# A change to a kernel

A Trainium2 kernel in raw Bass. Each change is traced through the code before it is run; then its result is given, and at the end why.

## The inputs

From the reference program:

~~~python
D_MODEL = 1024
BATCH = 1
SEQ = 512
DEPTH = 2
DEC_BATCH = 1
DEC_SEQ = 64
PAST_LEN = 256
CHUNK = 64
EPS = 1e-6
ROPE_THETA = 10000.0
D_FF = 2816
NEG = -1e30
MLP_CHUNK = 128
A_GROUPS = 4
A_GDIM = 64
A_WIDTH = A_GROUPS * A_GDIM
B_HEADS = 8
B_KV_HEADS = 2
B_HEAD_DIM = 64
B_GROUP = B_HEADS // B_KV_HEADS
B_Q = B_HEADS * B_HEAD_DIM
B_KV = B_KV_HEADS * B_HEAD_DIM
WINDOW = 128
C_HEADS = 4
C_Q_LORA = 384
C_KV_LORA = 128
C_NOPE = 64
C_ROPE = 32
C_V = 64
MLA_Q_BLOCK = 128
SPLIT_SIZES = (A_WIDTH, A_WIDTH, B_Q, B_KV, B_KV, C_Q_LORA, C_KV_LORA, C_ROPE)
D_IN = sum(SPLIT_SIZES)
D_MIX = A_WIDTH + B_Q + C_HEADS * C_V
kernel_name = "hymba_chunk_stream_encoder_step"
_drawn_inputs = setup_inputs
def setup_inputs(seed: int = 0) -> dict:
    key = jax.random.key(seed)
    ks = iter(jax.random.split(key, 32))
    def nrm(shape, scale):
        return jax.random.normal(next(ks), shape, jnp.float32) * scale
    def gain(shape):
        return 1.0 + nrm(shape, 0.02)
    swa_c = min(WINDOW, PAST_LEN)
    return {
        "x_prompt": nrm((BATCH, SEQ, D_MODEL), 1.0),
        "x_sample": nrm((DEC_BATCH, DEC_SEQ, D_MODEL), 1.0),
        "cache_swa_k": nrm((DEPTH, DEC_BATCH, swa_c, B_KV_HEADS, B_HEAD_DIM), 1.0),
        "cache_swa_v": nrm((DEPTH, DEC_BATCH, swa_c, B_KV_HEADS, B_HEAD_DIM), 1.0),
        "cache_mla_ckv": nrm((DEPTH, DEC_BATCH, PAST_LEN, C_KV_LORA), 1.0),
        "cache_mla_kpe": nrm((DEPTH, DEC_BATCH, PAST_LEN, C_ROPE), 1.0),
        "norm_ffn1": gain((DEPTH, D_MODEL)),
        "w1_gate": nrm((DEPTH, D_MODEL, D_FF), D_MODEL ** -0.5),
        "w1_up": nrm((DEPTH, D_MODEL, D_FF), D_MODEL ** -0.5),
        "w1_down": nrm((DEPTH, D_FF, D_MODEL), D_FF ** -0.5),
        "norm_mix": gain((DEPTH, D_MODEL)),
        "w_in": nrm((DEPTH, D_MODEL, D_IN), D_MODEL ** -0.5),
        "cm_w_s": nrm((DEPTH, A_GROUPS, MLP_CHUNK, MLP_CHUNK), MLP_CHUNK ** -0.5),
        "cm_b": 1.0 + nrm((DEPTH, A_GROUPS, MLP_CHUNK), 0.1),
        "swa_sink": nrm((DEPTH, B_HEADS), 0.5),
        "mla_norm_q": gain((DEPTH, C_Q_LORA)),
        "mla_w_uq": nrm((DEPTH, C_Q_LORA, C_HEADS * (C_NOPE + C_ROPE)), C_Q_LORA ** -0.5),
        "mla_w_uk": nrm((DEPTH, C_HEADS, C_KV_LORA, C_NOPE), C_KV_LORA ** -0.5),
        "mla_w_uv": nrm((DEPTH, C_HEADS, C_KV_LORA, C_V), C_KV_LORA ** -0.5),
        "mla_norm_kv": gain((DEPTH, C_KV_LORA)),
        "w_out": nrm((DEPTH, D_MIX, D_MODEL), D_MIX ** -0.5),
        "norm_ffn2": gain((DEPTH, D_MODEL)),
        "w2_gate": nrm((DEPTH, D_MODEL, D_FF), D_MODEL ** -0.5),
        "w2_up": nrm((DEPTH, D_MODEL, D_FF), D_MODEL ** -0.5),
        "w2_down": nrm((DEPTH, D_FF, D_MODEL), D_FF ** -0.5),
        "norm_final": gain((D_MODEL,)),
    }
def setup_inputs(seed=0):
    import zlib
    import numpy as np
    out = dict(_drawn_inputs(seed))
    spreads = {}
    factors = {'norm_ffn1': 4.591,
     'swa_sink': 64.0,
     'mla_norm_q': 8.0,
     'mla_norm_kv': 2.875,
     'norm_ffn2': 5.832,
     'norm_final': 7.832,
     'cache_swa_k': 4.142,
     'cache_swa_v': 3.46,
     'cache_mla_ckv': 6.667,
     'cache_mla_kpe': 8.0,
     'cm_b': 4.206}
    for name, (base, spread) in spreads.items():
        noise = np.random.default_rng([zlib.crc32(name.encode()), seed]).standard_normal(out[name].shape)
        drawn = base * np.exp(spread * noise) if base else spread * noise
        out[name] = __import__('jax').numpy.asarray(drawn.astype(out[name].dtype))
    for name, factor in factors.items():
        out[name] = (out[name] * factor).astype(out[name].dtype)
    return out
~~~

## The kernel

This version passes the check below. Parts that the changes do not touch are left out, as marked.

~~~python
from contextlib import ExitStack
import concourse.bass as bass
import numpy as np
from concourse import mybir
F32 = mybir.dt.float32
F32R = mybir.dt.float32r
ACT = mybir.ActivationFunctionType
ALU = mybir.AluOpType
AX_X = mybir.AxisListType.X
P = 128
D_MODEL, D_FF, DEPTH = 1024, 2816, 2
SEQ, DEC = 512, 64
NT = SEQ + DEC
HALF = NT // 2
KD = D_MODEL // P
# ... lines 16 to 30 left out
TILES = [(t * P, min(P, NT - t * P)) for t in range(5)]
# ... lines 32 to 44 left out
KP = KD // 2
PHASE = 7 * SETS
A11, A12, S1, S2, S3, S4, A22 = range(7)
B11, B21, B22, T1, T2, T3, T4 = range(7)
ALONE, FIRST, SECOND, THIRD = range(4)
# ... lines 50 to 52 left out
PRODUCTS = {A11: (B11, ALONE, None), A12: (B21, FIRST, 0), S1: (T1, SECOND, 0), S2: (T2, FIRST, 1),
            S3: (T3, SECOND, 1), S4: (B22, THIRD, 0), A22: (T4, THIRD, 1)}
C11, C12, C21, C22, U2, U4, U3, P1 = range(8)
def is_plain(layer, w):
    return w == 1 or layer == 0
def plain_before(layer, w):
    return layer + w
def set_number(layer, w, i, b):
    return layer * (2 * SETS) + (w * SETS + b) + 2 * i
# ... lines 62 to 89 left out
MIX = [t.partition("@")[0] for t in PLAN]
# ... lines 91 to 96 left out
    t0, nq = TILES[i]
# ... lines 98 to 101 left out
    t0, nq = TILES[i]
# ... lines 103 to 139 left out
for slots in (SLOT_ENDS, SLOT_STARTS):
    order = [slots[s] for s in MIX if s in slots]
# ... lines 142 to 205 left out
G_FFN1, G_MIX, G_FFN2, G_Q, G_KV = 0, 24, 40, 56, 62
N_GAINS = 64
def build(nc, a, outs):
    ctx = ExitStack()
    with ctx:
# ... lines 211 to 214 left out
        U = NT * 4
# ... lines 216 to 228 left out
        rms = sb("rms", [P, NT])
        sq_sum = sb("sq_sum", [P, NT])
        sq_tmp = sb("sq_tmp", [P, NT])
        ident = sb("ident", [P, P])
        root_tok = sb("root_tok", [P, 5])
        rot64 = sb("rot64", [P, P])
        rep32 = sb("rep32", [C_ROPE, P])
        mean_d = sb("mean_d", [P, P])
        gains = sb("gains", [P, N_GAINS])
        eps = sb("eps", [P, 1])
# ... lines 239 to 260 left out
        set_raw = [at("set_raw0", [P, KP, 2, 2 * P], F32, raw0), at("set_raw1", [P, KP, 2, 2 * P], F32, act0 + 40 * U)]
        ch = at("chunk_high", [P, 8, KP, P], F32R, high0)
        cl = at("chunk_low", [P, 8, KP, P], F32R, low0)
# ... lines 264 to 324 left out
        x_tok = at("x_tok", [P, 5, D_MODEL], F32, act0)
        g_rows = at("gain_rows", [N_GAINS, P], F32, act0 + 5 * D_MODEL * 4)
        y_tok = at("y_tok", [P, 5, D_MODEL], F32, act0)
        ps = [ctx.enter_context(nc.psum_tensor(f"pair{p}", [P, 2, 512], F32)) for p in range(4)]
        def halves(p):
            return ps[p][:, :, 0:HALF]
        def two(t):
            return t.rearrange("p (a n) -> p a n", a=2)
        def flat(p):
            return ps[p][:, :, :].rearrange("p a n -> p (a n)")
        def sem(name):
            return ctx.enter_context(nc.semaphore(name))
        waits_passed = sem("waits_passed")
# ... lines 338 to 344 stand in the diff
        sq_made, sq_added = sem("sq_made"), sem("sq_added")
        sum_done, root_done, rms_ready = sem("sum_done"), sem("root_done"), sem("rms_ready")
        g_scaled, silu_done, prod_ready = sem("g_scaled"), sem("silu_done"), sem("prod_ready")
        set_in = [sem(f"set_in{b}") for b in range(2)]
        chunk_high, chunk_sum, chunk_used = sem("chunk_high"), sem("chunk_sum"), sem("chunk_used")
        low_by_dve, low_by_pool = sem("low_by_dve"), sem("low_by_pool")
        left_made, out_made = sem("left_made"), sem("out_made")
        b12_high, b12_ready = sem("b12_high"), sem("b12_ready")
        t_even, t_odd, t_sum = sem("t_even"), sem("t_odd"), sem("t_sum")
        t_high = [sem(f"t_high{n}") for n in range(4)]
        t_ready = [sem(f"t_ready{n}") for n in range(7)]
        fh_ready, f_ready = sem("hidden_high_ready"), sem("hidden_ready")
        c_part_done = sem("c_part_done")
        cleared = sem("sq_sum_cleared")
# ... lines 359 to 367 stand in the diff
            eng.wait_ge(slot_used, layer * SLOTS + ahead + (RING + s + 1))
        def pe_did(eng, layer, name):
            if name in SLOT_ENDS:
# ... lines 371 to 380 left out
        N_MIX_IN = MIX_IN_FIRST + 16 * 3
        N_STORES = 9
        block = ctx.enter_context(nc.Block())
# ... lines 384 to 389 stand in the diff
                sp.dma_start(g_rows[row:row + src.shape[0], :], src).then_inc(gain_rows_in, 16)
            sp.dma_start(g_rows[2 * KD:3 * KD, :], a["norm_final"].rearrange("(m p) -> m p", p=P)).then_inc(gain_rows_in, 16)
            sp.dma_start(mean_d[:, :], a["const"][3]).then_inc(consts_in, 16)
            sp.dma_start(rot64[:, :], a["const"][1]).then_inc(consts_in, 16)
            sp.dma_start(rep32[:, :], a["const"][4, 0:C_ROPE]).then_inc(consts_in, 16)
            def into(s, layer, ahead, pairs):
                sp.wait_ge(low_ready, layer * SLOTS + ahead + (s + 1))
                stand_alone(sp)
                assert len(pairs) == slot_dmas(s)
                for dst, src in pairs:
                    sp.dma_start(dst, src).then_inc(raw_loaded[s % RAW], 16)
            def tiles(s, n, k0=0):
                return raw[s % RAW][:, k0 * P:(k0 + n) * P].rearrange("p (k c) -> p k c", c=P)
            def gate_up(layer, w, w_up, w_gate):
                def load(i, b):
                    cols = slice(i * 2 * P, (i + 1) * 2 * P) if isinstance(i, int) else bass.ds(i * (2 * P), 2 * P)
                    src = (w_up, w_gate)[b][layer].rearrange("(k p) n -> p k n", p=P)[:, :, cols]
                    stand_alone(sp)
# ... lines 408 to 419 stand in the diff
                load(0, 1)
                for b in range(2):
                    if is_plain(layer, w):
                        sp.wait_ge(low_by_pool, 2 * set_number(layer, w, 0, b) + 2)
                    else:
                        sp.wait_ge(low_by_dve, 5 * set_number(layer, w, 0, b) + 5)
                        sp.wait_ge(low_by_pool, 2 * set_number(layer, w, 0, b) + 2)
                    load(1, b)
                with sp.Fori(2, MP) as i:
                    for b in range(2):
                        sp.wait_ge(low_by_dve, 5 * set_number(layer, w, i, b) - 5)
                        sp.wait_ge(low_by_pool, 2 * set_number(layer, w, i, b) - 2)
                        load(i, b)
                sp.wait_ge(low_by_dve, 5 * set_number(layer, w, MP - 1, 1))
                sp.wait_ge(low_by_pool, 2 * set_number(layer, w, MP - 1, 1))
# ... lines 435 to 534 left out
            for t, (t0, n) in enumerate(TILES):
                sp.wait_ge(y_left, t + 1)
                sp.wait_ge(y_right, t + 1)
                dst = outs[0][0, t0:t0 + n, :] if t < 4 else outs[1][0]
                sp.dma_start(dst, y_tok[0:n, t, :]).then_inc(y_stored, 16)
            sp.wait_ge(mix_stored, 16 * N_STORES * DEPTH)
            sp.wait_ge(y_stored, 16 * len(TILES))
        @block.gpsimd
        def _(pool):
            pool.sem_inc(low_ready, RAW)
            low_of = lambda r, n: dict(out=wl[r % RING][:, 0:n], in0=raw[r % RAW][:, 0:n],
                                       in1=wh[r % RING][:, 0:n].bitcast(F32), op=ALU.subtract)
            def low(layer, s, ahead):
                pool.wait_ge(high_ready, layer * SLOTS + ahead + (s + 1))
                nc.gpsimd.tensor_tensor(**low_of(s, slot_size(s))).then_inc(low_ready, 1)
            def chunk_lows(q, b):
                for j in (A11, A12):
# ... lines 552 to 559 stand in the diff
                    nc.gpsimd.tensor_tensor(out=cl[:, js], in0=src, in1=ch[:, js].bitcast(F32), op=ALU.subtract).then_inc(low_by_pool, 1)
# ... lines 561 to 567 stand in the diff
                pool.wait_ge(low_ready, layer * SLOTS + (d + RAW + RING))
                for s in range(RING, 3 * KD):
                    low(layer, d + s, 0)
            for layer in range(DEPTH):
# ... lines 572 to 576 left out
        def _(act):
            def high(layer, s, ahead=0):
# ... lines 579 to 581 left out
                nc.scalar.activation(wh[s % RING][:, 0:n], raw[s % RAW][:, 0:n], ACT.Copy).then_inc(high_ready, 1)
# ... lines 583 to 595 left out
            def even(ph, p, count, gain_col):
# ... lines 597 to 599 left out
                nc.scalar.activation(tr[p // 2][:, p % 2, 0, B11, :], tf[p // 2][:, p % 2, 1, B11, :], ACT.Copy).then_inc(t_high[0], 1)
            def even_combined(ph, p):
                act.wait_ge(t_sum, ph * (4 * KP) + (4 * p + 1))
                nc.scalar.activation(tr[p // 2][:, p % 2, 0, T1, :], tf[p // 2][:, p % 2, 1, T1, :], ACT.Copy).then_inc(t_high[2], 1)
            def odd(ph, p, count, gain_col):
                act.wait_ge(h_ready, count + (2 * p + 2))
                nc.scalar.activation(tf[p // 2][:, p % 2, 1, B21:T1, :], two(h[:, 2 * p + 1, :]), ACT.Copy, scale=gain_at(gain_col + 2 * p + 1)).then_inc(t_odd, 1)
                act.wait_ge(t_odd, ph * KP + (p + 1))
                nc.scalar.activation(tr[p // 2][:, p % 2, 0, B21:T1, :], tf[p // 2][:, p % 2, 1, B21:T1, :], ACT.Copy).then_inc(t_high[1], 1)
            def combined(ph, p):
                act.wait_ge(t_sum, ph * (4 * KP) + (4 * p + 4))
                nc.scalar.activation(tr[p // 2][:, p % 2, 0, T2:, :], tf[p // 2][:, p % 2, 1, T2:, :], ACT.Copy).then_inc(t_high[3], 1)
            def chunk(q, b, j):
                if j in (A11, A12, A22):
                    act.wait_ge(set_in[b], 8 * q + (16 - 8 * b))
                    src = set_raw[b][:, :, int(j != A11), P:] if j == A22 else set_raw[b][:, :, int(j != A11), 0:P]
                else:
                    act.wait_ge(chunk_sum, 4 * q + (j - S1 + 1))
# ... lines 618 to 627 stand in the diff
                    c = 2 * i + (ph * KF + n)
                    act.wait_ge(g_scaled, c + 1)
                    g = acc[1][:, 2 * n:2 * n + 2, :]
                    nc.scalar.activation(g, g, ACT.Silu).then_inc(silu_done, 1)
                def during(i, b):
                    q = set_number(layer, w, i, b)
                    opens = isinstance(i, int) and i == 0
                    last = isinstance(i, int) and i == MP - 1 and b == 1
# ... lines 636 to 641 left out
                    nc.scalar.activation(acc[b][:, P1, :], ps[ALONE][:, b, 0:HALF], ACT.Copy).then_inc(left_made, 1)
# ... lines 643 to 658 left out
                    if b == 0 and not opens:
                        silu(i - 1, 0)
                        silu(i - 1, 1)
                    done(A12)
                    chunk(q + 1, 1 - b, A12)
                    if opens and b == 0:
# ... lines 665 to 672 stand in the diff
                                (lambda r: slot_done(act, layer, CC - 2 + r)) if w else (lambda r: None))
                    during(1, 0)
                    during(1, 1)
# ... lines 676 to 678 left out
                with act.Fori(2 if is_plain(layer, w) else 1, MP - 1) as i:
# ... lines 680 to 683 left out
            def split_hidden(ph, k):
                act.wait_ge(prod_ready, ph * KF + (k + 1))
                stand_alone(act)
                nc.scalar.activation(fh[:, k, :], hid[:, k, :], ACT.Copy).then_inc(fh_ready, 1)
# ... lines 688 to 700 left out
            def down_to_gate_up(layer):
                count, ph, gain_col = updates(layer, 2), 2 * layer + 2, layer * KD + (G_FFN1 + KD)
# ... lines 703 to 739 left out
            def opening(ph, q, count, gain_col, ahead, free):
                for p in range(KP):
                    act.wait_ge(h_ready, count + (2 * p + 1))
                    for half, (dst, signal) in enumerate(((tr[p // 2][:, p % 2, 0, B11, :], t_high[0]), (b12[:, p, 0, :], b12_high))):
                        nc.scalar.activation(dst, h[:, 2 * p, half * HALF:(half + 1) * HALF], ACT.Copy, scale=gain_at(gain_col + 2 * p)).then_inc(signal, 1)
                    ahead(2 * p)
                    act.wait_ge(h_ready, count + (2 * p + 2))
                    nc.scalar.activation(tr[p // 2][:, p % 2, 0, B21:T1, :], two(h[:, 2 * p + 1, :]), ACT.Copy, scale=gain_at(gain_col + 2 * p + 1)).then_inc(t_high[1], 1)
                    ahead(2 * p + 1)
                    if p in (1, 2):
                        free(p - 1)
                        plain_chunks(q, 0, p - 1)
                for m in range(KD):
                    square(m, count)
# ... lines 754 to 786 left out
            def mixing(layer):
# ... lines 788 to 800 left out
                for step in MIX:
# ... lines 802 to 813 left out
                    if kind == "z":
# ... lines 815 to 818 left out
                        else:
                            c = int(arg[2:])
                            dst = sq_tmp if c == 0 else sq_sum
# ... lines 822 to 835 left out
                    elif kind == "sumq":
                        dve_did(act, layer, "sumx.1")
                        for n, (src, width) in enumerate(((squares_tok, C_KV), (ps[p][:, 0, 0:5], C_Q))):
                            emit(nc.scalar.activation(roots[:, 5 * n:5 * n + 4], src[:, 0:4], ACT.Sqrt, bias=eps[:, 0:1],
                                                      scale=D_MODEL / width), f"{step}.{2 * n}")
                            emit(nc.scalar.activation(roots[0:DEC, 5 * n + 4:5 * n + 5], src[0:DEC, 4:5], ACT.Sqrt, bias=eps[0:DEC, 0:1],
                                                      scale=D_MODEL / width), f"{step}.{2 * n + 1}")
# ... lines 843 to 862 left out
                    elif kind == "ql":
                        pair, half = arg // 2, arg % 2
                        copy(qlT[:, 2 * pair:2 * pair + 2, half * HALF:(half + 1) * HALF], halves(p), f"{step}.0")
                    elif kind == "S":
                        i, jj, t0, nq, keys = swa_unit(arg)
                        W = sum(n for _, n in keys)
                        first = len(vector_ops(step)) - 7
# ... lines 870 to 875 left out
                    elif kind == "MS":
                        i, pair, t0, nq, keys = mla_unit(arg)
# ... lines 878 to 883 left out
                    elif kind in ("T", "MT"):
                        i, _, t0, nq, keys = (swa_unit if kind == "T" else mla_unit)(arg)
                        dst = probsT[buffer_of(step)]
# ... lines 887 to 890 left out
                        else:
                            full = len(keys) - 1
                            src = flat(p)[:, 0:full * w].rearrange("p (k c) -> p k c", k=full)[:, :, 0:used]
                            copy(dst[:, 0:full * w].rearrange("p (k c) -> p k c", k=full)[:, :, 0:used], src, f"{step}.0")
                            copy(dst[0:DEC, full * w:full * w + used], flat(p)[0:DEC, full * w:full * w + used], f"{step}.1")
                    elif kind == "O":
                        i, jj, t0, nq, keys = swa_unit(arg)
                        copy(mh[:, 2 + 2 * jj:4 + 2 * jj, t0:t0 + nq], ps[p][:, 0, 0:2 * nq].rearrange("p (j n) -> p j n", j=2), f"{step}.0")
                    elif kind == "vc":
                        if arg == 0:
                            copy(vc_tok[:, 0:4, :], flat(p).rearrange("p (t c) -> p t c", t=4), "vc:0.0")
                        else:
                            copy(vc_tok[:, 4:6, :], ps[p][:, 0, :].rearrange("p (t c) -> p t c", t=2), "vc:1.0")
                            copy(vc_tok[0:DEC, 6, :], ps[p][0:DEC, 1, 0:C_HEADS * C_V], "vc:1.1")
                    elif kind == "MO":
# ... lines 906 to 923 stand in the diff
            act.wait_ge(const_made, 3)
            opening(0, 0, 0, 0, ahead_of_first, lambda r: None)
            for layer in range(DEPTH):
# ... lines 927 to 930 left out
                opening(2 * layer + 1, set_number(layer, 1, 0, 0), updates(layer, 1), layer * KD + G_FFN2,
# ... lines 932 to 934 left out
            act.wait_ge(sum_done, 4 * DEPTH + 1)
            nc.scalar.activation(root_tok[:, 0:4], ps[3][:, 0, 0:4], ACT.Sqrt, bias=eps[:, 0:1]).then_inc(root_done, 1)
            nc.scalar.activation(root_tok[0:DEC, 4:5], ps[3][0:DEC, 0, 4:5], ACT.Sqrt, bias=eps[0:DEC, 0:1]).then_inc(root_done, 1)
            act.wait_ge(y_scale, 1)
            for t, (t0, n) in enumerate(TILES):
                act.wait_ge(y_done, t + 1)
                nc.scalar.activation(y_tok[0:n, t, 0:512], ps[t % 4][0:n, 0, :], ACT.Copy, scale=root_tok[0:n, t:t + 1]).then_inc(y_left, 1)
        @block.tensor
        def _(pe):
# ... lines 944 to 965 left out
            def gate_up(layer, w, x_count):
                ph = 2 * layer + w
                def one_set(i, b):
                    q = set_number(layer, w, i, b)
                    opens = isinstance(i, int) and i == 0
                    first = opens and b == 0
                    after_plain = isinstance(i, int) and i == 1 and b == 0
                    for j in range(7):
                        t, pair, half = PRODUCTS[j]
                        if j in (A11, A12):
                            pe.wait_ge(low_by_pool, 2 * q + {A11: 1, A12: 2}[j])
                        else:
                            pe.wait_ge(low_by_dve, 5 * q + {S1: 1, S2: 2, S3: 3, S4: 4, A22: 5}[j])
                        if opens and (b == 0 and j in (A11, A12, S1, S4)):
# ... lines 980 to 985 stand in the diff
                            pe.wait_ge(root_done, 2 * ph + 2)
                        if not first and j in (A12, S1, S4):
                            pe.wait_ge(out_made, 4 * q - 4 + {A12: 1, S1: 3, S4: 4}[j])
                        out = ps[pair][:, b if pair == ALONE else half, 0:HALF]
                        for p in range(KP):
                            if first or after_plain:
                                pe.wait_ge(t_ready[B21 if t == B22 else t], ph * KP + (p + 1))
                            for n, (c, x) in enumerate(((ch, 0), (ch, 1), (cl, 0))):
# ... lines 994 to 1025 stand in the diff
                    pe.wait_ge(sq_made, x_count + KD)
                    pe.wait_ge(h_ready, x_count + KD)
                    for n, src in enumerate(squares):
                        for half in range(2):
                            mm = nc.tensor.matmul(ps[3][:, half, 0:HALF], mean_d[:, :], src[:, half * HALF:(half + 1) * HALF],
                                                  start=n == 0, stop=n == KD - 1)
                    mm.then_inc(sum_done, 2)
# ... lines 1033 to 1070 left out
            def mixing(layer):
                s = ZIN
                for step in MIX:
# ... lines 1074 to 1105 left out
                    elif kind == "rkv":
                        for t, (t0, n) in enumerate(TILES):
                            dst = ps[p][:, 0, t * P:(t + 1) * P] if t < 4 else ps[p][:, 1, 0:n]
# ... lines 1109 to 1131 left out
                    elif kind in ("tv", "tckv", "tkpe", "tva"):
# ... lines 1133 to 1135 left out
                        for t, (t0, n) in enumerate(TILES):
                            dst = ps[p][0:n, 0, t * rows:(t + 1) * rows] if t < 4 else ps[p][0:n, 1, 0:rows]
# ... lines 1138 to 1141 left out
                    elif kind == "a":
                        for t, (_, n) in enumerate(TILES):
                            for g in (2 * arg, 2 * arg + 1):
                                r = 64 * (g % 2)
                                c = slice(g * A_GDIM, (g + 1) * A_GDIM)
                                dst = ps[p][r:r + 64, 0, t * P:(t + 1) * P] if t < 4 else ps[p][r:r + 64, 1, 0:n]
# ... lines 1148 to 1153 left out
                    elif kind == "ql":
                        pair, half = arg // 2, arg % 2
# ... lines 1156 to 1159 left out
                    elif kind == "S":
                        i, jj, t0, nq, keys = swa_unit(arg)
# ... lines 1162 to 1170 left out
                    elif kind == "MS":
                        i, pair, t0, nq, keys = mla_unit(arg)
# ... lines 1173 to 1183 left out
                    elif kind in ("T", "MT"):
                        i, _, t0, nq, keys = (swa_unit if kind == "T" else mla_unit)(arg)
# ... lines 1186 to 1192 left out
                    elif kind == "O":
                        i, jj, t0, nq, keys = swa_unit(arg)
# ... lines 1195 to 1206 left out
                    elif kind == "MO":
                        i, pair, t0, nq, keys = mla_unit(arg)
# ... lines 1209 to 1220 left out
            def c_part(layer):
                for m in range(KD):
# ... lines 1223 to 1229 left out
                        dve_did(pe, layer, max((f"MO:{n}.0" for n in range(UNITS)), key=DVE_STEPS.index))
                    if m >= 4:
                        pe.wait_ge(h_ready, updates(layer, 1) + (m - 3))
# ... lines 1233 to 1238 stand in the diff
                    pe.wait_ge(gain_rows_in, 6 * 16)
                    nc.tensor.transpose(ps[3][:, 1, 0:N_GAINS], g_rows[:, :], ident[0:N_GAINS, 0:N_GAINS]).then_inc(gains_T, 1)
                if m == 3:
                    pe.wait_ge(gains_ready, 1)
# ... lines 1243 to 1250 stand in the diff
            pe.wait_ge(consts_in, 3 * 16)
            for layer in range(DEPTH):
                gate_up(layer, 0, updates(layer, -1))
# ... lines 1254 to 1260 left out
            def y_chunk(t, m):
                t0, n = TILES[t]
                dst = ps[t % 4][0:n, m // 4, (m % 4) * P:(m % 4 + 1) * P]
                return nc.tensor.matmul(dst, h[:, m, t0:t0 + n], diag[:, m, :], start=True, stop=True)
            for t in range(3):
                pe.wait_ge(h_ready, last - 3 + t)
                if t == 0:
                    pe.wait_ge(h_ready, last - 1)
# ... lines 1269 to 1287 left out
        def _(dve):
# ... lines 1289 to 1315 left out
            def make_rms(roots, count):
                dve.wait_ge(root_done, 2 * roots + 2)
                nc.vector.reciprocal(rms[:, :], rms[:, :]).then_inc(rms_ready, 1)
                dve.wait_ge(rms_ready, count + 1)
            def block(b, k, m):
                return set_raw[b][:, :, k, m * P:(m + 1) * P]
            def combine(q, b, j):
                dve.wait_ge(set_in[b], 8 * q + (16 - 8 * b))
                if j == S1:
                    ins = nc.vector.tensor_tensor(cf[:, S1], block(b, 0, 1), block(b, 1, 1), ALU.add)
                elif j == S2:
                    dve.wait_ge(chunk_sum, 4 * q + 1)
                    ins = nc.vector.tensor_tensor(cf[:, S2], cf[:, S1], block(b, 0, 0), ALU.subtract)
                elif j == S3:
                    ins = nc.vector.tensor_tensor(cf[:, S3], block(b, 0, 1), block(b, 0, 0), ALU.subtract)
                else:
                    dve.wait_ge(chunk_sum, 4 * q + 2)
                    ins = nc.vector.tensor_tensor(cf[:, S4], block(b, 1, 0), cf[:, S2], ALU.subtract)
# ... lines 1334 to 1357 left out
            def t_low(ph, p, t):
                part = slice(t, t + (2 if t == B21 else 1))
# ... lines 1360 to 1367 left out
            def gate_up(layer, w, base_slot):
# ... lines 1369 to 1391 left out
                def during(i, b):
                    q = set_number(layer, w, i, b)
                    opens = isinstance(i, int) and i == 0
                    first = opens and b == 0
# ... lines 1396 to 1411 left out
                    else:
                        done(S1)
                        combine(q + 1, 1 - b, S1)
# ... lines 1415 to 1421 stand in the diff
                        dve.wait_ge(out_made, 4 * q - 4)
                    first_sums(q, b)
                    if not last:
                        combine(q + 1, 1 - b, S2)
                        chunk_low(q + 1, 1 - b, S1)
# ... lines 1427 to 1453 left out
                def plain_tiles():
                    q, gain_col, count = set_number(layer, w, 0, 0), layer * KD + (G_FFN1, G_FFN2)[w], updates(layer, (-1, 1)[w])
# ... lines 1456 to 1470 left out
                    for n in range(2):
                        dve.wait_ge(chunk_used, 7 * q + (10, 14)[n])
                        nc.vector.tensor_tensor(acc[1][:, 2 * n:2 * n + 2, :], halves(2 + n), two(rms[:, :]), ALU.mult).then_inc(g_scaled, 1)
                        if n == 0:
                            combine(q + 2, 0, S3)
                            combine(q + 2, 0, S4)
                            chunk_low(q + 2, 0, S2)
                            chunk_low(q + 2, 0, S3)
                            chunk_low(q + 2, 0, S4)
                        else:
                            chunk_low(q + 2, 0, A22)
                if is_plain(layer, w):
                    plain_tiles()
                    during(1, 0)
                    during(1, 1)
# ... lines 1486 to 1491 stand in the diff
                during(MP - 1, 0)
                during(MP - 1, 1)
            def low_for_pool(layer, s):
                dve.wait_ge(high_ready, layer * SLOTS + (s + 1))
                n = slot_size(s)
                nc.vector.tensor_tensor(wl[s % RING][:, 0:n], raw[s % RAW][:, 0:n], wh[s % RING][:, 0:n].bitcast(F32), ALU.subtract).then_inc(low_ready, 1)
# ... lines 1498 to 1502 left out
            def hidden_low(ph, k):
                dve.wait_ge(prod_ready, ph * KF + (k + 1))
                dve.wait_ge(fh_ready, ph * KF + (DOWN_ORDER.index(k) + 1))
                nc.vector.tensor_tensor(fl[:, k, :], hid[:, k, :], fh[:, k, :].bitcast(F32), ALU.subtract).then_inc(f_ready, 1)
# ... lines 1507 to 1514 left out
            def down_to_gate_up(layer):
                count, ph, gain_col = updates(layer, 2), 2 * layer + 2, layer * KD + (G_FFN1 + KD)
# ... lines 1517 to 1519 left out
                for m in range(KD):
# ... lines 1521 to 1547 left out
                    if m == KD - 1 and more:
# ... lines 1549 to 1553 left out
                        combine(q, 0, S4)
# ... lines 1555 to 1557 left out
                        chunk_low(q, 0, S4)
                        t_low(ph, 3, T4)
                        chunk_low(q, 0, A22)
                    add_square(count + m, 2 * KD * layer + KD + m)
# ... lines 1562 to 1568 stand in the diff
                def lows(m):
                    p, g, n = m // 2, m // 4, m // 2 % 2
                    if m % 2:
                        dve.wait_ge(t_high[1], ph * KP + (p + 1))
                        low(tr[g][:, n, 1, B21:T1, :], two(h[:, m, :]), m, tr[g][:, n, 0, B21:T1, :], t_ready[B21])
                    else:
                        dve.wait_ge(t_high[0], ph * KP + (p + 1))
                        low(tr[g][:, n, 1, B11, :], h[:, m, 0:HALF], m, tr[g][:, n, 0, B11, :], t_ready[B11])
                        dve.wait_ge(b12_high, b12_before * KP + (p + 1))
                        low(b12[:, p, 1, :], h[:, m, HALF:], m, b12[:, p, 0, :], b12_ready)
                for m in range(KD):
# ... lines 1580 to 1585 stand in the diff
                def emit(ins, name):
                    assert DVE_STEPS[emitted[0]] == name, (DVE_STEPS[emitted[0]], name)
                    emitted[0] += 1
                    ins.then_inc(dve_step, 1)
# ... lines 1590 to 1599 left out
                for step in MIX:
# ... lines 1601 to 1609 left out
                    if kind == "z":
# ... lines 1611 to 1614 left out
                        dst = {"k": zs[0], "v": vT, "q0": zs[1], "q1": zs[0], "q2": zs[1], "q3": zs[0], "va0": zs[1],
# ... lines 1616 to 1650 left out
                    elif kind == "rot":
                        src = {"k": zs[0], "q0": zs[1], "q1": zs[0], "q2": zs[1], "q3": zs[0], "kpe": kpe_rep, "qp": zs[1]}[arg]
                        dst = {"k": kT, "q0": qT[0], "q1": qT[1], "q2": qT[2], "q3": qT[3], "kpe": kpeT, "qp": qpT}[arg]
# ... lines 1654 to 1680 left out
                    elif kind in ("S", "MS"):
                        swa = kind == "S"
                        i, jj, t0, nq, keys = (swa_unit if swa else mla_unit)(arg)
# ... lines 1684 to 1725 left out
                    elif kind == "O":
                        i, jj, t0, nq, keys = swa_unit(arg)
                        js = slice(2 + 2 * jj, 4 + 2 * jj)
                        adid(f"{step}.0")
                        emit(nc.vector.tensor_tensor(ml[:, js, t0:t0 + nq], ps[p][:, 0, 0:2 * nq].rearrange("p (j n) -> p j n", j=2),
                                                     mh[:, js, t0:t0 + nq].bitcast(F32), ALU.subtract), names[0])
                    elif kind == "MO":
                        i, pair, t0, nq, keys = mla_unit(arg)
                        adid(f"{step}.0")
                        emit(nc.vector.tensor_tensor(ml[:, 6 + pair, t0:t0 + nq], ps[p][:, 0, 0:nq],
                                                     mh[:, 6 + pair, t0:t0 + nq].bitcast(F32), ALU.subtract), names[0])
# ... lines 1737 to 1739 left out
            nc.vector.memset(eps[:, :], EPS).then_inc(const_made, 1)
            nc.vector.memset(sq_sum[:, :], 0.0).then_inc(const_made, 1)
            nc.vector.memset(root_tok[:, :], 1.0).then_inc(const_made, 1)
# ... lines 1743 to 1752 stand in the diff
                mixing(layer)
                clear_sum(3 * layer + 1)
                def mixed(m):
                    if m == 0:
                        dve_did(dve, layer, DVE_STEPS[-1])
                    if m % 4 == 3:
                        slot_done(dve, layer, CC + m // 4)
# ... lines 1760 to 1766 stand in the diff
            nc.vector.reciprocal(root_tok[:, :], root_tok[:, :]).then_inc(y_scale, 1)
            dve.wait_ge(y_scale, 1)
            for t, (t0, n) in enumerate(TILES):
                dve.wait_ge(y_done, t + 1)
                nc.vector.tensor_scalar(y_tok[0:n, t, 512:1024], ps[t % 4][0:n, 1, :], root_tok[0:n, t:t + 1], None, ALU.mult).then_inc(y_right, 1)
_INS = ["x_prompt", "x_sample", "cache_swa_k", "cache_swa_v", "cache_mla_ckv", "cache_mla_kpe",
# ... lines 1773 to 1775 left out
_OUTS = [(1, SEQ, D_MODEL), (1, DEC, D_MODEL),
         (DEPTH, 1, WINDOW, B_KV_HEADS, B_DIM), (DEPTH, 1, WINDOW, B_KV_HEADS, B_DIM),
         (DEPTH, 1, SEQ, C_KV), (DEPTH, 1, SEQ, C_ROPE),
         (DEPTH, 1, DEC, B_KV_HEADS, B_DIM), (DEPTH, 1, DEC, B_KV_HEADS, B_DIM),
         (DEPTH, 1, DEC, C_KV), (DEPTH, 1, DEC, C_ROPE), (DEPTH, 1, DEC, A_WIDTH)]
def matrices():
    out = np.zeros((5, P, P), np.float32)
    out[0] = np.eye(P)
    for n, d in ((1, B_DIM), (2, C_ROPE)):
        for m in range(P):
            first = m % d < d // 2
# ... lines 1787 to 1790 left out
def rope_tables():
    pos = np.concatenate([np.arange(SEQ), PAST + np.arange(DEC)]).astype(np.float32)
    out = []
    for d in (B_DIM, C_ROPE):
        half = d // 2
# ... lines 1796 to 1800 left out
def kernel(**inputs):
# ... lines 1802 to 1813 left out
    outs = [nc.dram_tensor(f"out_{i}_dram", shape, _mybir.dt.float32, kind="ExternalOutput").ap()
# ... lines 1815 to 1818 left out
~~~

## The check

Each version is built for the chip and then run in the instruction-level simulator with its race detector on. The run must end, and the outputs must be finite and agree with the reference within bounds. A version can fail by a data race, a semaphore race, a deadlock, NaN or inf, wrong values, a read of memory that it has not written, or a refusal by the build. The simulator fills memory that was never written with NaN and refuses most reads of bytes that still belong to an earlier tile.

## Change 1, to the kernel above

~~~diff
--- before.py
+++ after.py
@@ -338,7 +338,8 @@
         raw_loaded = [sem(f"raw_loaded{r}") for r in range(RAW)]
         high_ready, low_ready, slot_used = sem("high_ready"), sem("low_ready"), sem("slot_used")
         ident_in, consts_in, gain_rows_in = sem("ident_in"), sem("consts_in"), sem("gain_rows_in")
-        x_in = [sem(f"x_in{f}") for f in range(2)]
+        x_in = [sem(f"x_in{f}") for f in range(4)]
+        x_sample_in = sem("x_sample_in")
         const_made, gains_T, gains_ready = sem("const_made"), sem("gains_transposed"), sem("gains_ready")
         xT_done = sem("xT_done")
         h_ready, xh_ready, x_ready = sem("h_ready"), sem("xh_ready"), sem("x_ready")
@@ -359,9 +360,10 @@
         pe_step, act_step, dve_step = sem("pe_step"), sem("act_step"), sem("dve_step")
         mix_in, table_in, mix_stored = sem("mix_in"), sem("table_in"), sem("mix_stored")
         y_done, y_stored, y_scale = sem("y_done"), sem("y_stored"), sem("y_scale")
+        spread_made, rms_spread, scale_made = sem("spread_made"), sem("rms_spread"), sem("scale_made")
         diag_made, out_scaled = sem("diag_made"), sem("out_scaled")
         y_left, y_right = sem("y_left"), sem("y_right")
-        h_part = sem("h_sample_part")
+        h_by_act, first_low = sem("h_by_act"), sem("first_low")
         def stand_alone(eng):
             eng.sem_inc(waits_passed, 1)
         def slot_done(eng, layer, s, ahead=0):
@@ -384,6 +386,7 @@
         @block.sync
         def _(sp):
             sp.dma_start(ident[:, :], a["const"][0]).then_inc(ident_in, 16)
+            sp.dma_start(x_tok[0:DEC, 4, :], a["x_sample"][0]).then_inc(x_sample_in, 16)
             for row, name in ((0, "norm_ffn1"), (G_MIX, "norm_mix"), (G_FFN2, "norm_ffn2"),
                               (G_Q, "mla_norm_q"), (G_KV, "mla_norm_kv")):
                 src = a[name].rearrange("l (m p) -> (l m) p", p=P)
@@ -408,12 +411,12 @@
                     sp.dma_start(set_raw[b][:, :, :, :].rearrange("p q e c -> p (q e) c"), src).then_inc(set_in[b], 16)
                 sp.wait_ge(low_ready, layer * SLOTS + ((F1D, F2D)[w] + RAW))
                 if layer == 0 and w == 0:
-                    sp.wait_ge(x_in[0], 32)
+                    sp.wait_ge(x_in[2], 16)
                 load(0, 0)
                 if w == 0:
                     sp.wait_ge(slot_used, layer * SLOTS + RING)
                     if layer == 0:
-                        sp.wait_ge(xT_done, KD)
+                        sp.wait_ge(x_in[3], 16)
                 else:
                     sp.wait_ge(h_ready, updates(layer, 1) + 1)
                     sp.wait_ge(mix_stored, (layer + 1) * (16 * N_STORES))
@@ -552,8 +555,13 @@
                     pool.wait_ge(chunk_high, 7 * q + (j + 1))
                     nc.gpsimd.tensor_tensor(out=cl[:, j], in0=set_raw[b][:, :, int(j == A12), 0:P], in1=ch[:, j].bitcast(F32),
                                             op=ALU.subtract).then_inc(low_by_pool, 1)
-            def plain_lows(q, b):
+            def plain_lows(layer, w, b):
+                q = set_number(layer, w, 0, b)
                 for n in range(2):
+                    if b == 0 and n == 0:
+                        pool.wait_ge(first_low, layer + w + 1)
+                        pool.sem_inc(low_by_pool, 1)
+                        continue
                     pool.wait_ge(chunk_high, 7 * q + (3, 7)[n])
                     js = slice(4 * b + 2 * n, 4 * b + 2 * n + 2)
                     src = set_raw[b][:, :, :, n * P:(n + 1) * P].rearrange("p q e c -> p e q c")
@@ -561,7 +569,7 @@
             def ffn(layer, w, d):
                 if is_plain(layer, w):
                     for b in range(2):
-                        plain_lows(set_number(layer, w, 0, b), b)
+                        plain_lows(layer, w, b)
                 with pool.Fori(1 if is_plain(layer, w) else 0, MP) as i:
                     for b in range(2):
                         chunk_lows(set_number(layer, w, i, b), b)
@@ -618,10 +626,18 @@
                     src = cf[:, j]
                 nc.scalar.activation(ch[:, j], src, ACT.Copy).then_inc(chunk_high, 1)
             def root(count):
-                for half in range(2):
-                    act.wait_ge(sum_done, 2 * count + (half + 1))
-                    nc.scalar.activation(rms[:, half * HALF:(half + 1) * HALF], ps[ALONE][:, 1, 0:HALF], ACT.Sqrt,
-                                         bias=eps[:, 0:1]).then_inc(root_done, 1)
+                act.wait_ge(sum_done, 2 * count + 2)
+                nc.scalar.activation(root_tok[:, 0:4], ps[ALONE][:, 1, 0:4], ACT.Sqrt, bias=eps[:, 0:1]).then_inc(root_done, 1)
+                nc.scalar.activation(root_tok[0:DEC, 4:5], ps[ALONE][0:DEC, 1, 4:5], ACT.Sqrt, bias=eps[0:DEC, 0:1]).then_inc(root_done, 1)
+            def spread(count):
+                act.wait_ge(rms_ready, count + 1)
+                for t, (t0, n) in enumerate(TILES):
+                    ins = nc.scalar.activation(sq_tmp[0:n, t0:t0 + n], ident[0:n, 0:n], ACT.Copy, scale=root_tok[0:n, t:t + 1])
+                ins.then_inc(spread_made, 1)
+            def keep_scale(part):
+                act.wait_ge(scale_made, part + 1)
+                dst, src = (rms[:, 0:SEQ], ps[ALONE][:, 0, :]) if part == 0 else (rms[:, SEQ:NT], ps[ALONE][:, 0, 0:DEC])
+                nc.scalar.activation(dst, src, ACT.Copy, scale=float(D_MODEL)).then_inc(rms_spread, 1)
             def gate_up(layer, w, base_slot):
                 ph = 2 * layer + w
                 def silu(i, n):
@@ -665,8 +681,14 @@
                         root(ph)
                     for j in (S1, S2, S3, S4):
                         chunk(q + 1, 1 - b, j)
+                        if opens and b == 1 and j == S1:
+                            spread(3 * layer + 2 * w)
+                        if opens and b == 1 and j == S4:
+                            keep_scale(0)
                     done(A22)
                     chunk(q + 1, 1 - b, A22)
+                    if opens and b == 1:
+                        keep_scale(1)
                 if is_plain(layer, w):
                     gain_col = layer * KD + (G_FFN1, G_FFN2)[w]
                     plain_tiles(layer, w, gain_col, updates(layer, (-1, 1)[w]),
@@ -906,18 +928,16 @@
                         i, pair, t0, nq, keys = mla_unit(arg)
                         copy(mh[:, 6 + pair, t0:t0 + nq], ps[p][:, 0, 0:nq], f"{step}.0")
                 assert emitted[0] == len(ACT_STEPS)
-            for f in range(2):
-                c = slice(f * (D_MODEL // 2), (f + 1) * (D_MODEL // 2))
+            for f in range(4):
+                c = slice(f * (D_MODEL // 4), (f + 1) * (D_MODEL // 4))
                 act.dma_start(x_tok[:, 0:4, c], a["x_prompt"][0].rearrange("(t p) d -> p t d", p=P)[:, :, c]).then_inc(x_in[f], 16)
-                act.dma_start(x_tok[0:DEC, 4, c], a["x_sample"][0, :, c]).then_inc(x_in[f], 16)
-            def sample_part(m):
+            def x_copy(m):
                 act.wait_ge(xT_done, m + 1)
-                nc.scalar.activation(h[:, m, SEQ:NT], ps[m % 4][:, 1, 0:DEC], ACT.Copy).then_inc(h_part, 1)
+                nc.scalar.activation(h[:, m, :], flat(m % 4)[:, 0:NT], ACT.Copy).then_inc(h_by_act, 1)
             def ahead_of_first(m):
-                if 2 <= m + 2 < KD:
-                    sample_part(m + 2)
-            sample_part(0)
-            sample_part(1)
+                if m % 2 == 0 and m + 2 < KD:
+                    x_copy(m + 2)
+            x_copy(0)
             act.wait_ge(gains_T, 1)
             nc.scalar.activation(gains[:, :], ps[3][:, 1, 0:N_GAINS], ACT.Copy).then_inc(gains_ready, 1)
             act.wait_ge(gains_ready, 1)
@@ -980,6 +1000,8 @@
                             pe.wait_ge(h_ready, x_count + {A11: 5, A12: 6, S1: 7, S4: 8}[j])
                         if j == A11 and not opens:
                             pe.wait_ge(left_made, q - 1)
+                            if not is_plain(layer, w) and isinstance(i, int) and i == 1 and b == 0:
+                                pe.wait_ge(rms_spread, 2)
                         if after_plain and j in (A12, S1, S4):
                             pe.wait_ge(*{A12: (left_made, q), S1: (g_scaled, ph * KF + 1), S4: (g_scaled, ph * KF + 2)}[j])
                         if j == A11 and opens and b == 1:
@@ -994,32 +1016,45 @@
                                 mm = nc.tensor.matmul(out, c[:, j, p, :], tr[p // 2][:, p % 2, x, t, :], start=p == 0 and n == 0,
                                                       stop=p == KP - 1 and n == 2)
                         mm.then_inc(chunk_used, 1)
-                        if first and j in (S4, A22):
-                            mean_square(int(j == A22))
-                def mean_square(half):
-                    if half == 0:
-                        pe.wait_ge(sq_added, 2 * KD * layer + 1)
+                        if first and j == S4:
+                            mean_square()
+                        if opens and b == 1 and j in (S4, A22):
+                            spread_scale(int(j == A22))
+                def mean_square():
+                    pe.wait_ge(sq_added, 2 * KD * layer + 1)
+                    for t, (t0, n) in enumerate(TILES):
+                        mm = nc.tensor.matmul(ps[ALONE][0:n, 1, t:t + 1], sq_sum[:, t0:t0 + n], mean_d[:, 0:1], start=True, stop=True)
+                    mm.then_inc(sum_done, 2)
+                def spread_scale(part):
+                    if part == 0:
+                        pe.wait_ge(spread_made, 1)
+                        for t0, n in TILES[:4]:
+                            mm = nc.tensor.matmul(ps[ALONE][:, 0, t0:t0 + n], mean_d[:, :], sq_tmp[:, t0:t0 + n], start=True, stop=True)
                     else:
-                        pe.wait_ge(root_done, 2 * ph + 1)
-                    nc.tensor.matmul(ps[ALONE][:, 1, 0:HALF], mean_d[:, :], sq_sum[:, half * HALF:(half + 1) * HALF],
-                                     start=True, stop=True).then_inc(sum_done, 1)
+                        pe.wait_ge(rms_spread, 1)
+                        mm = nc.tensor.matmul(ps[ALONE][:, 0, 0:DEC], mean_d[0:DEC, :], sq_tmp[0:DEC, SEQ:NT], start=True, stop=True)
+                    mm.then_inc(scale_made, 1)
                 def plain_tile(b, n):
                     q = set_number(layer, w, 0, b)
                     pe.wait_ge(h_ready, x_count + (5 + 2 * b + n))
-                    pe.wait_ge(low_by_pool, 2 * q + (n + 1))
+                    if b == 0 and n == 0:
+                        pe.wait_ge(first_low, plain_before(layer, w) + 1)
+                    else:
+                        pe.wait_ge(low_by_pool, 2 * q + (n + 1))
                     if b == 1 and n == 1:
                         pe.wait_ge(root_done, 2 * ph + 2)
-                    for e in range(2):
-                        j = 4 * b + 2 * n + e
-                        for p in range(KP):
-                            if b == 0 and n == 0:
+                    arrival = b == 0 and n == 0
+                    order = [(e, p) for p in range(KP) for e in range(2)] if arrival else [(e, p) for e in range(2) for p in range(KP)]
+                    for at_k, (e, p) in enumerate(order):
+                            j = 4 * b + 2 * n + e
+                            if arrival:
                                 for signal, count in ((t_ready[B21], ph * KP),) if e else ((t_ready[B11], ph * KP), (b12_ready, plain_before(layer, w) * KP)):
                                     pe.wait_ge(signal, count + (p + 1))
                             for k, (c, x) in enumerate(((ch, 0), (ch, 1), (cl, 0))):
                                 for half in range(2):
                                     src = tr[p // 2][:, p % 2, x, B21 + half, :] if e else b12[:, p, x, :] if half else tr[p // 2][:, p % 2, x, B11, :]
                                     mm = nc.tensor.matmul(ps[2 * b + n][:, half, 0:HALF], c[:, j, p, :], src,
-                                                          start=e == 0 and p == 0 and k == 0, stop=e == 1 and p == KP - 1 and k == 2)
+                                                          start=at_k == 0 and k == 0, stop=at_k == KD - 1 and k == 2)
                     mm.then_inc(chunk_used, (3, 4)[n])
                 if is_plain(layer, w):
                     plain_tile(0, 0)
@@ -1233,6 +1268,9 @@
                     tiles = [(*tile_w(s, 4 * k + c), mh[:, 6 + k, :], ml[:, 6 + k, :]) for k in range(2)]
                     mm = product(m % 4, tiles)
                     mm.then_inc(slot_used if c == 3 else c_part_done, 1)
+            pe.wait_ge(const_made, 2)
+            for n in range(3):
+                nc.tensor.matmul(ps[0][:, 0, 0:HALF], sq_sum[:, 0:P], sq_sum[:, 0:HALF], start=True, stop=True)
             pe.wait_ge(ident_in, 16)
             for m in range(KD):
                 if m == 2:
@@ -1243,8 +1281,10 @@
                 if m >= 4:
                     pe.wait_ge(h_ready, m - 3)
                 for t, (t0, n) in enumerate(TILES):
-                    if t == 0 and m % (KD // 2) == 0:
-                        pe.wait_ge(x_in[m // (KD // 2)], 32)
+                    if t == 0 and m % 2 == 0:
+                        pe.wait_ge(x_in[m // 2], 16)
+                    if t == 4 and m == 0:
+                        pe.wait_ge(x_sample_in, 16)
                     dst = ps[m % 4][:, 0, t * P:(t + 1) * P] if t < 4 else ps[m % 4][:, 1, 0:n]
                     mm = nc.tensor.transpose(dst, x_tok[0:n, t, m * P:(m + 1) * P], ident[0:n, 0:n])
                 mm.then_inc(xT_done, 1)
@@ -1415,7 +1455,8 @@
                     if finish:
                         tile_out(i - 1, 0)
                     if b == 1 and opens:
-                        make_rms(ph, 3 * layer + 2 * w)
+                        dve.wait_ge(root_done, 2 * ph + 2)
+                        nc.vector.reciprocal(root_tok[:, :], root_tok[:, :]).then_inc(rms_ready, 1)
                     done(S2)
                     if not opens:
                         dve.wait_ge(prod_ready, 2 * i + (ph * KF - (1 if finish else 0)))
@@ -1486,6 +1527,7 @@
                 else:
                     during(0, 0)
                     during(0, 1)
+                    dve.wait_ge(rms_spread, 2)
                 with dve.Fori(2 if is_plain(layer, w) else 1, MP - 1) as i:
                     for b in range(2):
                         during(i, b)
@@ -1562,7 +1604,7 @@
                     if m == 0 and not more:
                         for n in range(KD):
                             nc.vector.tensor_scalar(diag[:, n, :], ident[:, :], gain_of(gain_col + n), None, ALU.mult).then_inc(diag_made, 1)
-            def opening(ph, b12_before, gain_col, arrive):
+            def opening(ph, q, b12_before, gain_col, arrive):
                 def low(out, x, m, high, signal):
                     nc.vector.scalar_tensor_tensor(out=out, in0=x, scalar=gain_of(gain_col + m), in1=high.bitcast(F32),
                                                    op0=ALU.mult, op1=ALU.subtract).then_inc(signal, 1)
@@ -1580,6 +1622,10 @@
                     arrive(m)
                     if m:
                         lows(m - 1)
+                    if m == KD - 3:
+                        dve.wait_ge(chunk_high, 7 * q + 3)
+                        src = set_raw[0][:, :, :, 0:P].rearrange("p q e c -> p e q c")
+                        nc.vector.tensor_tensor(cl[:, 0:2], src, ch[:, 0:2].bitcast(F32), ALU.subtract).then_inc(first_low, 1)
                 lows(KD - 1)
             def mixing(layer):
                 emitted = [0]
@@ -1743,10 +1789,13 @@
             dve.sem_inc(sq_added, 1)
             dve.wait_ge(const_made, 3)
             def arrive(m):
-                dve.wait_ge(xT_done, m + 1)
-                dve.wait_ge(h_part, m + 1)
-                nc.vector.tensor_copy(h[:, m, 0:SEQ], ps[m % 4][:, 0, :]).then_inc(h_ready, 1)
-            opening(0, 0, 0, arrive)
+                if m % 2 == 0:
+                    dve.wait_ge(h_by_act, m // 2 + 1)
+                    dve.sem_inc(h_ready, 1)
+                else:
+                    dve.wait_ge(xT_done, m + 1)
+                    nc.vector.tensor_copy(h[:, m, :], flat(m % 4)[:, 0:NT]).then_inc(h_ready, 1)
+            opening(0, 0, 0, 0, arrive)
             for layer in range(DEPTH):
                 gate_up(layer, 0, F1D)
                 down_to_mixing(layer)
@@ -1760,7 +1809,7 @@
                     else:
                         dve.wait_ge(c_part_done, layer * (KD - 2) + (m - m // 4 + 1))
                     add_out(m, m % 4, 1.0)
-                opening(2 * layer + 1, plain_before(layer, 1), layer * KD + G_FFN2, mixed)
+                opening(2 * layer + 1, set_number(layer, 1, 0, 0), plain_before(layer, 1), layer * KD + G_FFN2, mixed)
                 gate_up(layer, 1, F2D)
                 down_to_gate_up(layer)
             dve.wait_ge(root_done, 4 * DEPTH + 2)
~~~

### Trace

1. The hunks, in order.
 - Semaphores: `x_in` goes from 2 to 4. `x_sample_in`, `spread_made`, `rms_spread`, `scale_made`, `h_by_act` and `first_low` are new, and `h_part` goes.
 - sync: the sample DMA moves here, and two pacing waits change to `x_in[2]` and `x_in[3]`.
 - gpsimd: the first plain low becomes a wait on `first_low` plus `pool.sem_inc(low_by_pool, 1)`.
 - scalar: `root` writes `root_tok`; `spread` writes `sq_tmp`; `keep_scale` writes `rms` from pair 0 bank 0. Input DMAs come in four parts, and `x_copy` handles even chunks.
 - tensor: new wait on `rms_spread`, new `mean_square` and `spread_scale`, reordered `plain_tile`, warm-up matmuls, new input waits.
 - vector: reciprocal on `root_tok`, wait on `rms_spread`, first low in `opening`, and a new `arrive`.

2. Inputs. `x_in[f]` gets one DMA of 16 for columns 256f to 256f+255, which are chunks 2f and 2f+1. PE waits `x_in[m // 2], 16` at m = 0, 2, 4, 6, and waits `x_sample_in` before the first t = 4 read. Each byte has a writer and a wait. `x_tok` spans 20,480 bytes from `act0`; `set_raw1` starts at 40U = 92,160 bytes past it, so the changed sync waits protect no overlap there.

3. Warm-up matmuls read `sq_sum` after `const_made` 2. The printed memsets run eps, then `sq_sum`, so 2 means zeros are there. Bank 0 of pair 0 is rewritten later by PE itself, whose matmuls complete in program order.

4. Does the first low break a count? `first_low` rises once per plain phase. (0,0), (0,1) and (1,1) give `layer + w + 1` = 1, 2, 3, and PE waits the same through `plain_before`. DVE writes `cl[:, 0:2]` after `chunk_high` 7q+3, the threshold the pool used, with the same source view. Sync reloads set 0 after `low_by_pool` 2q+2; the pool adds its unit only after `first_low`, so the raw block has been read. Deadlock? At m = 5 DVE has issued six arrivals, while ACT reaches `plain_chunks(q, 0, 0)` at the end of p = 1, needing four. It closes.

5. Reordered `plain_tile(0, 0)`: eight steps (p, e). `start` falls at `at_k == 0 and k == 0` for both halves, `stop` at `at_k == 7`. Each half has its own bank, so each bank is opened once. The waits on B11, B12 and B21 precede the reads of their p.

6. Root and spread. `opens` in `during` occurs only for the non-plain phase (layer 1, w 0), so fixed thresholds `spread_made` 1, `scale_made` 1 and 2, `rms_spread` 1 and 2 are each met once. `sum_done` reaches 2·2+2 = 6. `mean_square` puts token t0+r in row r, column t, of bank 1. The reciprocal follows `root_done` 6, and `spread` waits `rms_ready` 4. The matmul with `mean_d` divides by 1024 if it is the mean matrix, as its name and the later `D_MODEL / width` scale indicate; `scale=float(D_MODEL)` undoes that. `sq_tmp` is written on all the rows read: 128 for four tiles, 64 for the last. Its next ACT writer follows `keep_scale(1)`, hence PE's reads.

7. Is bank 0 of pair 0 rewritten while `keep_scale(1)` reads it? PE's next A11 on bank 0 is set (1,0). The guard `pe.wait_ge(rms_spread, 2)` is emitted only if `i` is the integer 1 there. The PE loop call lines are left out, so whether it is emitted cannot be settled. It remains a possible hazard without counting as a finding. DVE's wait on `rms_spread` likewise sits after `during(0, 1)`; the scaling lines inside are left out.

8. `x_copy` and `arrive`. ACT copies `flat(m % 4)[:, 0:NT]`, 576 fp32 across two banks, into `h`; reading several banks in one instruction is allowed by the Trainium skill (Advanced Engine Details). For even m DVE does `dve.wait_ge(h_by_act, m // 2 + 1)` then `dve.sem_inc(h_ready, 1)`. For odd m the increment hangs on the `tensor_copy`.

9. Is `h_ready` still a count in order? First trips on DVE: m = 0, bare increment; m = 1, `tensor_copy` of chunk 1 with an increment at completion; then `lows(0)`; m = 2, wait `h_by_act` 2, bare increment. The Trainium skill (PSUM, engine versus sequencer instructions) says a sequencer-only increment waits for prior instructions to be dispatched, not completed, and is no completion signal. So the increment of m = 2 may land before that of copy 1.

10. Does another wait order them? `h_by_act` 2 comes from `x_copy(2)`, which ACT issues in `ahead(0)`, after `h_ready` 1 and `xT_done` 3; neither depends on DVE's copy of chunk 1. `lows(0)` waits `t_high[0]` and `b12_high`, both produced after `h_ready` 1 only. No printed wait makes copy 1 complete first.

11. Consequence. ACT, p = 0, waits `h_ready` 2 and reads `h[:, 1, :]`. By then `x_copy(2)` is issued, so increments 0 and 2 can make 2 with chunk 1 unfinished. The same wait can be met by copy 1 or by the bare increment. `lows(1)` inherits it through `t_high[1]`.

12. A middle trip: copy 3 on DVE, then `h_by_act` 3 from `x_copy(4)`, issued once `h_ready` is 3. Thus copy 1 is in by then, but copy 3 is again unordered with the bare increment of m = 4, and ACT's `h_ready` 4 is ambiguous. At the last pair, copy 5 stands likewise with m = 6. Before the change every increment was attached to a DVE `tensor_copy`, so this is new.

13. The pool's bare increment compared: at (0,0) no earlier pool unit of `low_by_pool` exists. Later phases are behind `first_low`, which lies beyond PE's use of the preceding lows, so it closes.

14. Weighing. Counts, banks and values otherwise hold in the printed lines. The earliest fault met is the mixed use of `h_ready`, in the input phase, ahead of the unsettled hazard of step 7. It rests on the bare increment not awaiting the earlier copy; if the simulator runs it behind that copy, the version may well pass. The forecast is a semaphore race on `h_ready`, held with moderate confidence.

Verdict before the run: it fails with a semaphore race (chance of passing: 45 in 100).

### Result

The version failed with a semaphore race.

~~~text
SemaphoreRace: DVE (I-14911) increments semaphore 118:h_ready from 2 to 3 and is not ordered after PE (I-3882)'s wait for it >= 2, which can be met by DVE (I-14905) (incremented it to 2) and also by this update: on hardware the wait may pass after either.
~~~

## Trying a fix

Step 9 found this fault. DVE's update from 2 to 3 is the bare increment for m = 2, its update to 2 belongs to copy 1, and PE's wait is `h_ready` 2 at m = 5. The bare increment must follow copy 1's completion; the same holds at m = 4 and 6.

~~~diff
--- before.py
+++ after.py
@@ -1792,4 +1792,6 @@
                 if m % 2 == 0:
                     dve.wait_ge(h_by_act, m // 2 + 1)
+                    if m:
+                        dve.wait_ge(h_ready, m)
                     dve.sem_inc(h_ready, 1)
                 else:
~~~

At m = 2, 4 and 6 DVE waits for all m earlier increments, the odd copy's included, before its bare one. Each increment then follows those that any lower wait counts, so the fault closes. The waited copy is already issued and all its inputs are awaited, so no deadlock arises and no count changes. What remains is a second fault behind this one, chiefly the unsettled `rms_spread` guard on bank 0 of pair 0. Chance of passing: 84 in 100.

The patched version passed the check.

The run confirms that the detector accepts the new order and that the `rms_spread` guard raised no report; the patched version was not run on a chip. The patch cures the fault: the bare increments of chunks 2, 4 and 6 now each follow the copy before them. It gives up only the overlap of DVE's bare increment, and what follows it, with that copy's end. No other printed place shows a need for mending; `pool.sem_inc(low_by_pool, 1)` stays as it was.

## Why change 1 failed

The deciding rule is the Trainium skill's (PSUM, engine versus sequencer instructions): a sequencer-only increment waits for earlier instructions to be dispatched, not completed. Before the change, the DVE copies of all chunks carried their own increments on one in-order queue. By that page a chip could be harmed: PE could overwrite pair 1 during the copy, or ACT could read chunk 1 of `h` too early. No chip run shows it.

The trace in hindsight. Steps 9 and 10 decided it. Step 11 follows ACT's wait for the count, while the message names PE's, which the trace does not mention. Step 14's doubt is settled: the message shows the copy's increment to 2 ahead of the bare one to 3, yet the race detector does not assume that order. Step 7 rests on left-out loop calls and step 13 on unprinted ordering. The patched version keeps both places, and its pass reports no fault in either; it settles nothing about a chip.

To carry over. When a change splits one counted semaphore between increments attached to engine instructions and bare `sem_inc` calls on the same queue, list every engine's wait on that count. For each wait, check that every increment it does not count is ordered after the wait itself or after the increments it counts; a bare increment is not ordered after an earlier engine instruction's completion by its place in the queue alone.
